# Ordering of the Vector-engine combine steps against the Scalar-engine snapshots in the seven-product pair loop, in a two-layer conv/retention kernel

A Trainium2 kernel in raw Bass, reviewed for correctness before it was run.

## The reference

~~~python
import jax, jax.numpy as jnp
from jax import lax
import numpy as np
D_MODEL = 1024
BATCH = 1
SEQ = 1024
DEPTH = 2
DEC_BATCH = 1
DEC_SEQ = 64
PAST_LEN = 128
CHUNK = 64
D_CONV = D_MODEL
CONV_W = 3
RET_HEADS = 4
RET_DK = D_MODEL // 8
RET_DV = D_MODEL // 4
D_QK = RET_HEADS * RET_DK
D_RV = RET_HEADS * RET_DV
IN_SIZES = (D_CONV, D_CONV, D_CONV, D_CONV, D_QK, D_QK, D_RV, D_RV, D_MODEL, D_MODEL)
D_IN = sum(IN_SIZES)
ROPE_BASE = 10000.0
EPS = 1e-6
kernel_name = "gated_shortconv_retention_stream_step"
def rmsnorm(x, g):
    xf = x.astype(jnp.float32)
    y = xf * lax.rsqrt(jnp.mean(xf * xf, axis=-1, keepdims=True) + EPS)
    return (y * g.astype(jnp.float32)).astype(x.dtype)
def head_norm(o):
    return o * lax.rsqrt(jnp.mean(o * o, axis=-1, keepdims=True) + EPS)
def rotary(x, pos):
    half = RET_DK // 2
    inv = 1.0 / (ROPE_BASE ** (jnp.arange(half, dtype=jnp.float32) / half))
    ang = pos.astype(jnp.float32)[:, None] * inv[None, :]
    cos = jnp.cos(ang)[None, :, None, :]
    sin = jnp.sin(ang)[None, :, None, :]
    xf = x.astype(jnp.float32)
    x1, x2 = xf[..., :half], xf[..., half:]
    return jnp.concatenate([x1 * cos - x2 * sin, x1 * sin + x2 * cos], axis=-1)
def retention_chunk(q, k, v, s_prev, log_gamma):
    L = q.shape[2]
    idx = jnp.arange(L, dtype=jnp.float32)
    rel = idx[:, None] - idx[None, :]
    lg = log_gamma[:, None, None]
    decay = jnp.where(rel >= 0, jnp.exp(lg * jnp.maximum(rel, 0.0)), 0.0)
    scores = jnp.einsum('bhid,bhjd->bhij', q, k) * decay[None]
    o = jnp.einsum('bhij,bhjv->bhiv', scores, v)
    q_dec = jnp.exp(log_gamma[:, None] * (idx + 1.0))[None, :, :, None]
    o = o + jnp.einsum('bhid,bhdv->bhiv', q, s_prev) * q_dec
    k_dec = jnp.exp(log_gamma[:, None] * (L - 1.0 - idx))[None, :, :, None]
    s_new = (jnp.exp(log_gamma * L)[None, :, None, None] * s_prev
             + jnp.einsum('bhjd,bhjv->bhdv', k * k_dec, v))
    return o, s_new
def retention(q, k, v, s_prev, log_gamma):
    Bn, T = q.shape[0], q.shape[1]
    q, k, v = (a.transpose(0, 2, 1, 3) for a in (q, k, v))
    if T <= CHUNK:
        o, s = retention_chunk(q, k, v, s_prev, log_gamma)
    else:
        n = T // CHUNK
        def to_chunks(a):
            return a.reshape(Bn, RET_HEADS, n, CHUNK, a.shape[-1]).transpose(2, 0, 1, 3, 4)
        def body(s, qkv):
            qc, kc, vc = qkv
            oc, s_next = retention_chunk(qc, kc, vc, s, log_gamma)
            return s_next, oc
        s, oc = lax.scan(body, s_prev, (to_chunks(q), to_chunks(k), to_chunks(v)))
        o = oc.transpose(1, 2, 0, 3, 4).reshape(Bn, RET_HEADS, T, RET_DV)
    return o.transpose(0, 2, 1, 3), s
def mixer_layer(x, conv_buf, s_prev, pos, g, w_in, conv_w, w_a, w_r, w_o, log_gamma):
    Bn, T, _ = x.shape
    h = rmsnorm(x, g)
    p = h @ w_in
    split_at = np.cumsum(IN_SIZES)[:-1].tolist()
    hc, b, c, z_a, q, k, v, z_r, g_a, g_r = jnp.split(p, split_at, axis=-1)
    u = c * hc
    u_pad = jnp.concatenate([conv_buf.astype(u.dtype), u], axis=1)
    conv = (conv_w[0] * u_pad[:, 0:T] + conv_w[1] * u_pad[:, 1:T + 1]
            + conv_w[2] * u_pad[:, 2:T + 2])
    a = ((b * conv) * jax.nn.silu(z_a)) @ w_a
    new_buf = u_pad[:, -(CONV_W - 1):]
    qr = rotary(q.reshape(Bn, T, RET_HEADS, RET_DK), pos)
    kr = rotary(k.reshape(Bn, T, RET_HEADS, RET_DK), pos) * (RET_DK ** -0.5)
    vr = v.reshape(Bn, T, RET_HEADS, RET_DV).astype(jnp.float32)
    o, s_new = retention(qr, kr, vr, s_prev.astype(jnp.float32), log_gamma)
    o = head_norm(o).astype(x.dtype).reshape(Bn, T, D_RV)
    r = (o * jax.nn.silu(z_r)) @ w_r
    merged = jax.nn.sigmoid(g_a) * a + jax.nn.sigmoid(g_r) * r
    return x + merged @ w_o, new_buf, s_new
def setup_inputs(seed: int = 0) -> dict:
    key = jax.random.key(seed)
    ks = jax.random.split(key, 12)
    f32 = jnp.float32
    x_prompt = jax.random.normal(ks[0], (BATCH, SEQ, D_MODEL), f32)
    x_sample = jax.random.normal(ks[1], (DEC_BATCH, DEC_SEQ, D_MODEL), f32)
    state_conv = jax.random.normal(ks[2], (DEPTH, DEC_BATCH, CONV_W - 1, D_CONV), f32)
    state_ret = 0.5 * jax.random.normal(ks[3], (DEPTH, DEC_BATCH, RET_HEADS, RET_DK, RET_DV), f32)
    norm_g = 1.0 + 0.02 * jax.random.normal(ks[4], (DEPTH, D_MODEL), f32)
    w_in = jax.random.normal(ks[5], (DEPTH, D_MODEL, D_IN), f32) * D_MODEL ** -0.5
    conv_w = jax.random.normal(ks[6], (DEPTH, CONV_W, D_CONV), f32) * CONV_W ** -0.5
    w_a = jax.random.normal(ks[7], (DEPTH, D_CONV, D_MODEL), f32) * D_CONV ** -0.5
    w_r = jax.random.normal(ks[8], (DEPTH, D_RV, D_MODEL), f32) * D_RV ** -0.5
    w_o = jax.random.normal(ks[9], (DEPTH, D_MODEL, D_MODEL), f32) * D_MODEL ** -0.5
    final_g = 1.0 + 0.02 * jax.random.normal(ks[10], (D_MODEL,), f32)
    return {"x_prompt": x_prompt, "x_sample": x_sample, "state_conv": state_conv,
            "state_ret": state_ret, "norm_g": norm_g, "w_in": w_in, "conv_w": conv_w,
            "w_a": w_a, "w_r": w_r, "w_o": w_o, "final_g": final_g}
def reference(x_prompt, x_sample, state_conv, state_ret, norm_g, w_in, conv_w, w_a, w_r, w_o, final_g):
    log_gamma = jnp.log(1.0 - 2.0 ** (-5.0 - jnp.arange(RET_HEADS, dtype=jnp.float32)))
    Bp, Tp = x_prompt.shape[0], x_prompt.shape[1]
    Ts = x_sample.shape[1]
    pos_p = jnp.arange(Tp, dtype=jnp.int32)
    pos_s = PAST_LEN + jnp.arange(Ts, dtype=jnp.int32)
    buf_p0 = jnp.zeros((Bp, CONV_W - 1, D_CONV), x_prompt.dtype)
    s_p0 = jnp.zeros((Bp, RET_HEADS, RET_DK, RET_DV), jnp.float32)
    xp, xs = x_prompt, x_sample
    conv_p, ret_p, conv_s, ret_s = [], [], [], []
    for l in range(DEPTH):
        xp, bp, sp = mixer_layer(xp, buf_p0, s_p0, pos_p, norm_g[l], w_in[l], conv_w[l],
                                 w_a[l], w_r[l], w_o[l], log_gamma)
        xs, bs, ss = mixer_layer(xs, state_conv[l], state_ret[l], pos_s, norm_g[l], w_in[l],
                                 conv_w[l], w_a[l], w_r[l], w_o[l], log_gamma)
        conv_p.append(bp)
        ret_p.append(sp)
        conv_s.append(bs)
        ret_s.append(ss)
    y_prompt = rmsnorm(xp, final_g)
    y_sample = rmsnorm(xs, final_g)
    return (y_prompt, y_sample, jnp.stack(conv_p), jnp.stack(ret_p), jnp.stack(conv_s), jnp.stack(ret_s))
_drawn_inputs = setup_inputs
def setup_inputs(seed=0):
    import zlib
    import numpy as np
    out = dict(_drawn_inputs(seed))
    spreads = {}
    factors = {}
    for name, (base, spread) in spreads.items():
        noise = np.random.default_rng([zlib.crc32(name.encode()), seed]).standard_normal(out[name].shape)
        drawn = base * np.exp(spread * noise) if base else spread * noise
        out[name] = __import__('jax').numpy.asarray(drawn.astype(out[name].dtype))
    for name, factor in factors.items():
        out[name] = (out[name] * factor).astype(out[name].dtype)
    return out
~~~

## The kernel before

This version failed with a data race:

~~~text
PsumBankConflict: PSUM bank conflict (core 0): DVE READ(ps) and the earlier Activation READ(ps) both use PSUM bank 0, partitions 0-31, and nothing orders them: the earlier instruction is Activation instruction #78 and engine DVE is only synchronized with Activation instructions through #77. Two engines may not access one 2048-byte PSUM bank within the same 32-partition quadrant at the same time, reads included and whether or not their bytes overlap (here partitions 0-127 on Activation and 0-127 on DVE): the bank is one single-ported RAM per partition and the hardware does not arbitrate. On trn2 the NEFF runs to completion and NRT reports TRAINIUM_NC_ERROR_TYPE_PSUM_COLLISION (NRT_EXEC_COMPLETED_WITH_ERR, code 1004), a colliding read can return corrupted data and a colliding Activation or DVE write is mostly dropped; measured for every pairing of a PE write, an Activation read or write and a DVE read or write in one block, clean across quadrants and across banks. Order the two with a semaphore wait, or put them on different banks. (neuron-cc's scheduler fences such pairs, in a pass concourse does not run; Tile serializes the accesses to each PSUM bank.)
Prior Instruction I-3180 : ACT Activation wait:S[t_added]>=16 out=[dt.float32@snap3_178_set:[[544, 128], [1, 544]]] in=[dt.float32@ps_set:[[4096, 128], [512, 2], [1, 272]], 0, 1, 0] func=ActivationFunctionType.Copy  update:S[snapped]++1
[cut]
~~~

Parts that the change does not touch are left out, as marked.

~~~python
import concourse.bass as bass
from concourse import mybir
from contextlib import ExitStack
F32 = mybir.dt.float32
F32R = mybir.dt.float32r
BF16 = mybir.dt.bfloat16
ALU = mybir.AluOpType
ACT = mybir.ActivationFunctionType
P = 128
D = 1024
KT = D // P
SEQ, DEC, PAST = 1024, 64, 128
LAYERS = 2
HEADS, DK, DV = 4, 128, 256
CHUNK = 128
NCH = SEQ // CHUNK
SAMP = SEQ
TAIL = SAMP + DEC
COLS = TAIL
U_SAMP = SEQ + 2
BANK = 512
HALF = COLS // 2
PART = HALF // 2
THIRD = 364
LAST = COLS - 2 * THIRD
EPS = 1e-6
Y_POOL = (2, 5)
Y_DVE = (0, 1, 3, 4, 6, 7, 8)
HC, B_, C_, ZA, Q_, K_, V_, ZR, GA, GR = 0, 1024, 2048, 3072, 4096, 4608, 5120, 6144, 7168, 8192
MASK, KDEC, KDECS, OA_, OB_, G128, G64 = 0, 128, 129, 130, 131, 132, 133
NHC = 134
PG, PW, PS = 0, 16, 64
NPAR = 96
PAIRS = [(kind, m) for m in range(KT) for kind in "AB"] + [(kind, h) for h in range(HEADS) for kind in "VZK"] \
    + [("G", m) for m in range(1, KT)]
NP = len(PAIRS)
U_G, U_A, U_R, U_O, NU = 0, 2, 10, 18, 26
M1, M2, M5, M6, M3, M7, M4 = range(7)
B11, B21, T1_, T2_, B22, T3_, T4_ = range(7)
REGION = (0, 2, 4, 0, 4, 0, 6)
FRESH = (True, True, True, False, False, False, True)
# ... lines 42 to 64 left out
STORES_BEFORE, STORED_AT = [], {}
# ... lines 66 to 71 left out
STORES = tuple(_count)
DVE_OUTS = [sum(len(stores_of(i)) for i in range(n) if PAIRS[i][0] != "G") for n in range(NP + 1)]
ACT_OUTS = [2 + sum(len(stores_of(i)) for i in range(n) if PAIRS[i][0] == "G") for n in range(NP + 1)]
def pair_count(l, n):
    return l * ((NP + 1 - n % 2) // 2) + n // 2 + 1
def build(nc, x_prompt, x_sample, state_conv, state_ret, norm_g, w_in, conv_w, w_a, w_r, w_o, final_g,
          rope_c, head_c, ident_c, y_prompt, y_sample, conv_p, ret_p, conv_s, ret_s, x_keep):
    with ExitStack() as ctx:
        kept = {what: nc.dram_tensor(what + "_keep", (n, P, COLS), F32, kind="Internal").ap()
# ... lines 81 to 92 left out
        TILE = COLS * 4
        QUAD = 4 * TILE
# ... lines 95 to 108 left out
        E = [place(f"e{b}", [P, COLS], F32, offset=QB12 + b * TILE) for b in range(4)]
# ... lines 110 to 126 left out
        U = place("U", [P, COLS + 8], F32)
# ... lines 128 to 130 left out
        XB = (X0, X1)
# ... lines 132 to 158 left out
        I = ident[:, :]
# ... lines 160 to 172 left out
        S = place("S", [P, NCH + 2, DV], F32, offset=e)
# ... lines 174 to 180 left out
        K = place("K", [P, NCH + 1, DK], F32, offset=e)
# ... lines 182 to 184 left out
        ps = ctx.enter_context(nc.psum_tensor("ps", [P, 8, BANK], F32))
# ... lines 186 to 195 left out
        G_BANKS = ((0, 1, 2, 6), (3, 4, 5, 7))
# ... lines 197 to 208 left out
        def sem(name):
            return ctx.enter_context(nc.semaphore(name))
# ... lines 211 to 221 left out
        s_added, s_high, s_low_pool, s_low_dve = sem("s_added"), sem("s_high"), sem("s_low_pool"), sem("s_low_dve")
        product_done, snapped, combined = sem("product_done"), sem("snapped"), sem("combined")
        e_stored = [sem(f"e_stored{b}") for b in range(4)]
        g0_stored = [sem(f"g0_stored{b}") for b in range(2)]
# ... lines 226 to 267 left out
        C_X, C_S, NC_ = 0, 1, 2
# ... lines 269 to 591 left out
        def _(act):
# ... lines 593 to 650 left out
            def take(l, n, i):
# ... lines 652 to 655 left out
                if n == 0:
                    act.wait_ge(t_added, 16 * (l + 1))
                do(parts(snap[i][:, :]), region((0, 4, 0, 0)[i]), ACT.Copy).then_inc(snapped, 1)
            def swap(l, n, j):
                g = l * NP + n
# ... lines 661 to 689 left out
                t = l * KT + m
                act.wait_ge(unit_done, l * NU + U_A + m + 1)
                if t:
                    act.wait_ge(a_stored, 16 * t)
                if m == 0:
                    act.wait_ge(out_dve, (l + 1) * DVE_OUTS[NP])
                for psum, cols in slot_pieces(0):
                    i = do(cols(a_out), psum, ACT.Copy)
                i.then_inc(a_taken, 1)
            def squares(n, part, rows, c0, srcs):
                for j, src in enumerate(srcs):
                    i = do(junk[j][0:rows, :], src, ACT.Square, accum_out=sums[0:rows, c0 + j:c0 + j + 1])
                i.then_inc(o_squared, 1)
            def high_o(l, k):
                act.wait_ge(o_loaded[k], 16 * (l + 1))
                do(o[k][0][:, :], o[k][2][:, :], ACT.Copy).then_inc(o_high, 1)
            def high_m(l, m):
                act.wait_ge(merged_sum, l * KT + m + 1)
                if m == KT // 2:
                    act.wait_ge(states_stored, 32 * HEADS * (l + 1))
                do(merged[m][0][:, :], gate_in[m % 2][:, :], ACT.Copy).then_inc(m_high, 1)
            for l in range(LAYERS):
                if l == 0:
                    for k in range(KT):
                        high_h(0, k, x[:, k, :])
                copy_rstd(l)
                scale_xs(l, 0)
                scale_xs(l, 1)
                high_t(l, 0)
                high_t(l, 1)
                gate_first(l, 0)
                high_w(l, 0, M1)
                scale_xs(l, 2)
                high_w(l, 0, M2)
                high_t(l, 2)
                scale_xs(l, 3)
                high_w(l, 0, M5)
                high_w(l, 0, M6)
                high_t(l, 3)
                gate_first(l, 1)
                high_w(l, 0, M3)
                high_w(l, 0, M7)
                high_w(l, 0, M4)
                for n in range(NP):
                    more = n + 1 < NP
                    if n and PAIRS[n - 1][0] != "A":
                        finish(l, n - 1)
                    take(l, n, 0)
                    if more:
                        high_w(l, n + 1, M1)
                    if n and PAIRS[n - 1][0] == "A":
                        finish(l, n - 1)
                    if more:
                        high_w(l, n + 1, M2)
                    take(l, n, 1)
                    if more:
                        high_w(l, n + 1, M5)
                    take(l, n, 2)
                    if more:
                        high_w(l, n + 1, M6)
                        high_w(l, n + 1, M3)
                    else:
                        high_prod(l, 0)
                        high_prod(l, 1)
                    if PAIRS[n][0] == "K":
                        swap(l, n, 0)
                    take(l, n, 3)
                    if more:
                        high_w(l, n + 1, M7)
                        high_w(l, n + 1, M4)
                    else:
                        for k in range(2, 5):
                            high_prod(l, k)
                finish(l, NP - 1)
                for h in range(HEADS):
                    hn = l * HEADS + h
                    if h:
                        act.wait_ge(b_done, (hn - 1) * NB + S_O + 1)
                        squares(hn - 1, 2, P, 4, [by_value(sm_b)[:, c, :] for c in range(4)])
                    act.wait_ge(a_done, hn * NA + A_K + 1)
                    act.wait_ge(hc_loaded, 16 * (l + 1))
                    do(K_hi[:, :, :], by_chunk(sm_a), ACT.Identity, scale=hc[:, h, KDEC:KDEC + 1]).then_inc(k_high, 1)
                    if h == 0:
                        for k in range(5, KT):
                            high_prod(l, k)
                    act.wait_ge(a_done, hn * NA + A_V0 + 1)
                    do(V_hi[h % 2][:, :, 0:P], by_chunk(sm_a), ACT.Copy).then_inc(v_high, 1)
                    take_a(l, 2 * h)
                    act.wait_ge(decayed_ready, hn + 1)
                    if h == 0:
                        for b in (2, 3):
                            act.wait_ge(e_stored[b], 16 * (l + 1) * STORES[b])
                    do(Pr_hi[:, :, :], decayed[:, :, :], ACT.Copy).then_inc(pr_high, 1)
                    act.wait_ge(b_done, hn * NB + S_V1 + 1)
                    do(V_hi[h % 2][:, :, P:DV], by_chunk(sm_b), ACT.Copy).then_inc(v_high, 1)
                    act.wait_ge(c_done, hn * NC_ + C_X + 1)
                    do(K[0:DEC, NCH, :], k_s, ACT.Identity, scale=hc[0:DEC, h, KDECS:KDECS + 1])
                    do(V[h % 2][0:DEC, NCH, :], v_s, ACT.Copy).then_inc(sample_copied, 1)
                    act.wait_ge(c_done, hn * NC_ + C_S + 1)
                    squares(hn, 0, DEC, 8, [out_s])
                    act.wait_ge(a_done, hn * NA + A_O + 1)
                    squares(hn, 1, P, 0, [by_value(sm_a)[:, c, :] for c in range(4)])
                    take_a(l, 2 * h + 1)
                for k in range(2):
                    high_o(l, k)
                act.wait_ge(b_done, (l * HEADS + HEADS - 1) * NB + S_O + 1)
                squares(l * HEADS + HEADS - 1, 2, P, 4, [by_value(sm_b)[:, c, :] for c in range(4)])
                for k in range(2, 6):
                    high_o(l, k)
                for v in range(2):
                    act.wait_ge(b_free, 5 * (l * HEADS + HEADS - 1) + 4 + v)
                    do(o[6 + v][0][:, :], o_out[v][:, :], ACT.Copy).then_inc(o_high, 1)
                for m in range(KT):
                    high_m(l, m)
                for m in range(KT):
                    act.wait_ge(o_taken, l * KT + m + 1)
                    src = XB[m % 2] if l < LAYERS - 1 else x_end[:, m, :]
                    if l < LAYERS - 1:
                        high_h(l + 1, m, src)
                    if m == 0:
                        act.wait_ge(m_ready, l * KT + KT)
                        do(acc[:, :], src, ACT.Square).then_inc(squared, 1)
                    elif m < KT - 1:
                        act.wait_ge(ssq_added, l * (KT - 1) + m - 1)
                        do(sq[:, :], src, ACT.Square).then_inc(squared, 1)
            act.wait_ge(norm_power, LAYERS + 1)
            for c in Y_POOL:
                act.wait_ge(y_turned, c + 1)
                a = 2 * BANK * (c % 3)
                do(y_rows[:, c, :], psf[:, a:a + D], ACT.Copy, scale=power[:, c:c + 1]).then_inc(y_scaled, 1)
        @block.vector
        def _(dve):
            V_ = nc.vector
            tt, stt = V_.tensor_tensor, V_.scalar_tensor_tensor
            wrote = [0]
            def done(i):
                i.then_inc(dve_wrote, 1)
                wrote[0] += 1
                return wrote[0]
            def after(n):
                dve.wait_ge(dve_wrote, n)
            V_.memset(means[:, :], 1.0).then_inc(set_once, 1)
            for c in (1, 3, 5, 7, NCH):
                dve.wait_ge(rows_turned, c + 1)
                a, n = chunk_cols(c)
                b = 3 * BANK * (c % 2)
                V_.tensor_copy(x[:, :, a:a + n], psf[:, b:b + KT * n].rearrange("p (k n) -> p k n", k=KT)).then_inc(x_cols_dve, 1)
            dve.wait_ge(rows_squared, NCH + 1)
            dve.wait_ge(set_once, 1)
            V_.tensor_scalar(means[:, 0:NCH], sums[:, 0:NCH], 1.0 / D, EPS, ALU.mult, ALU.add)
            V_.tensor_scalar(means[0:DEC, 8:9], sums[0:DEC, 8:9], 1.0 / D, EPS, ALU.mult, ALU.add).then_inc(mean_ready, 1)
            dve.wait_ge(params_ready, 1)
            V_.memset(U[:, 0:2], 0.0).then_inc(set_once, 1)
            dve.wait_ge(x_cols_act, 4)
            dve.wait_ge(x_cols_dve, 5)
            def low_h(l, k, src):
                scale = par[:, PG + l * KT + k:PG + l * KT + k + 1]
                for half, i in enumerate((B11, "B12") if k < 4 else (B21, B22)):
                    dve.wait_ge(act_high, 2 * (l * KT + k) + half + 1)
                    r = stt(t_lo[i][:, k % 4, :], src[:, half * HALF:(half + 1) * HALF], scale,
                            t_hi[i][:, k % 4, :].bitcast(F32), ALU.mult, ALU.subtract)
                r.then_inc(act_ready, 1)
            def norm_means(l):
                dve.wait_ge(norm_summed, l + 1)
                V_.tensor_scalar(means[:, 0:NCH], ps[:, 3, 0:NCH], 1.0 / D, EPS, ALU.mult, ALU.add)
                d = done(V_.tensor_scalar(means[0:DEC, 8:9], ps[0:DEC, 3, 8:9], 1.0 / D, EPS, ALU.mult, ALU.add))
                after(d)
                stt(means[:, 0:NCH], ps[:, 3, 16:16 + NCH], 1.0 / D, means[:, 0:NCH], ALU.mult, ALU.add)
                stt(means[0:DEC, 8:9], ps[0:DEC, 3, 24:25], 1.0 / D, means[0:DEC, 8:9], ALU.mult, ALU.add).then_inc(mean_ready, 1)
            def norm_diag(k):
                dve.wait_ge(norm_power, k + 1)
                if k:
                    dve.wait_ge(x_stored[KT - 2], 16 * (k + 1))
                tt(X0[:, 0:SEQ].rearrange("p (c n) -> p c n", n=P), I[:, None, :].to_broadcast([P, NCH, P]),
                   power[:, 0:NCH, None].to_broadcast([P, NCH, P]), ALU.mult)
                V_.tensor_scalar(X0[0:DEC, SAMP:TAIL], I[0:DEC, 0:DEC], power[0:DEC, 8:9], None, ALU.mult).then_inc(diag_ready, 1)
            def low_t(l, k):
                dve.wait_ge(t_added, 16 * l + 4 * k + 4)
                for order, i in enumerate((T1_, T3_, T2_, T4_)):
                    dve.wait_ge(t_high, 16 * l + 4 * k + order + 1)
                    r = tt(t_lo[i][:, k, :], t_raw[i][:, k, :], t_hi[i][:, k, :].bitcast(F32), ALU.subtract)
                r.then_inc(t_ready, 1)
            def gate_first(l, j):
                dve.wait_ge(unit_done, l * NU + U_G + j + 1)
                dve.wait_ge(rstd_copied, 2 * (l + 1))
                if j == 1 and l:
                    dve.wait_ge(x_stored[KT - 1], 16 * (l + 1))
                b0, b3 = G_BANKS[j][0], G_BANKS[j][3]
                tt(parts(XB[j][:, 0:3 * PART]), ps[:, b0:b0 + 3, 0:PART], parts(rs[:, 0:3 * PART]), ALU.mult)
                i = tt(XB[j][:, 3 * PART:COLS], ps[:, b3, 0:PART], rs[:, 3 * PART:COLS], ALU.mult)
                i.then_inc(g_scaled, 1)
            def low_w(l, n, j):
                g = l * NP + n
                dve.wait_ge(s_high, 7 * g + j + 1)
                src = w_pair[n % 2][:, 1, 4:8, :] if j == M4 else (sA if j == M3 else sB)[:, :, :]
                tt(s_lo[j][:, :, :], src, s_hi[j][:, :, :].bitcast(F32), ALU.subtract).then_inc(s_low_dve, 1)
            def combine(l, n, q):
                g = l * NP + n
                b = pair_buffers(n)[(0, 0, 1, 1)[q]]
                dve.wait_ge(product_done, 7 * g + (M2, M3, M7, M4)[q] + 1)
                dve.wait_ge(snapped, 4 * g + (1, 3, 2, 4)[q])
                dve.wait_ge(e_stored[b], 16 * (l * STORES[b] + STORES_BEFORE[n][b]))
                out = E[b][:, 0:HALF] if q in (0, 3) else E[b][:, HALF:COLS]
                psum, kept_part = region((2, 4, 0, 6)[q]), parts(snap[(0, 2, 1, 3)[q]][:, :])
                if q < 3:
                    tt(parts(out), psum, kept_part, ALU.add).then_inc(combined, 1)
                else:
                    tt(parts(out), kept_part, psum, ALU.subtract).then_inc(combined, 1)
            def tap(w, back):
                for out, u, n in ((0, 2, SEQ), (SAMP, 2 + U_SAMP, DEC)):
                    i = stt(X1[:, out:out + n], U[:, u - back:u - back + n], par[:, w:w + 1], X1[:, out:out + n], ALU.mult, ALU.add)
                return i
            def conv_input(l, n):
                g, m = l * NP + n, PAIRS[n][1]
                dve.wait_ge(combined, 4 * g + 4)
                dve.wait_ge(rstd_copied, 2 * (l + 1))
                tt(E[0][:, :], E[0][:, :], rs[:, :], ALU.mult)
                d = done(tt(E[1][:, :], E[1][:, :], rs[:, :], ALU.mult))
                if m == 0:
                    for j in range(2):
                        dve.wait_ge(g0_stored[j], 16 * (l + 1))
                    dve.wait_ge(conv_stored, 64 * l)
                    dve.wait_ge(set_once, 2)
                after(d)
                tt(U[:, 2:2 + SEQ], E[0][:, 0:SEQ], E[1][:, 0:SEQ], ALU.mult)
                d = done(tt(U[:, 2 + U_SAMP:2 + U_SAMP + DEC], E[0][:, SAMP:TAIL], E[1][:, SAMP:TAIL], ALU.mult))
                after(d)
                V_.tensor_copy(conv_keep[:, 0, :, m], U[:, SEQ:2 + SEQ])
                V_.tensor_copy(conv_keep[:, 1, :, m], U[:, U_SAMP + DEC:2 + U_SAMP + DEC]).then_inc(conv_kept, 1)
                s = PS + l * 16 + m
                V_.tensor_copy(U[:, 2 + SEQ:3 + SEQ], par[:, s:s + 1])
                V_.tensor_copy(U[:, 3 + SEQ:4 + SEQ], par[:, s + 8:s + 9]).then_inc(u_ready, 1)
            def conv_taps(l, n):
                m = PAIRS[n][1]
                dve.wait_ge(conv_first, l * KT + m + 1)
                dve.wait_ge(u_ready, l * KT + m + 1)
                after(done(tap(PW + l * 24 + 8 + m, 1)))
                return done(tap(PW + l * 24 + m, 2))
            taps_done = [0]
            def finish(l, n):
                kind, m = PAIRS[n]
                g, t = l * NP + n, l * KT + m
                dve.wait_ge(combined, 4 * g + 4)
                if kind == "B":
                    tt(E[3][:, :], E[3][:, :], rs[:, :], ALU.mult).then_inc(za_scaled, 1)
                    after(taps_done[0])
                    after(done(tt(E[2][:, :], E[2][:, :], X1, ALU.mult)))
                    tt(E[2][:, :], E[2][:, :], rs[:, :], ALU.mult)
                    dve.wait_ge(za_gate, t + 1)
                    after(done(tt(E[3][:, :], E[3][:, :], E[1][:, :], ALU.mult)))
                    tt(E[3][:, :], E[3][:, :], E[2][:, :], ALU.mult).then_inc(out_dve, 1)
                elif kind == "V":
                    for b in range(2):
                        tt(E[b][:, :], E[b][:, :], rs[:, :], ALU.mult).then_inc(out_dve, 1)
                elif kind == "Z":
                    for b in (2, 3):
                        tt(E[b][:, :], E[b][:, :], rs[:, :], ALU.mult).then_inc(z_scaled, 1)
                    for j in range(2):
                        dve.wait_ge(z_gate, 2 * (l * HEADS + m) + j + 1)
                        dve.wait_ge(z_scaled, 2 * (l * HEADS + m) + j + 1)
                        tt(E[2 + j][:, :], E[2 + j][:, :], XB[1 - j], ALU.mult).then_inc(out_dve, 1)
                elif kind == "K":
                    dve.wait_ge(rope_loaded, 32 * (l * HEADS + m + 1))
                    for j in range(2):
                        d = done(tt(XB[j], XB[j], rs[:, :], ALU.mult))
                    after(d)
                    for j in range(2):
                        dve.wait_ge(swapped, 4 * (l * HEADS + m) + 2 * j + 2)
                        scale = (DK ** -0.5, 1.0)[j]
                        stt(E[j][:, :], E[j][:, :], scale, XB[0], ALU.mult, ALU.mult)
                        d = done(stt(E[2 + j][:, :], E[2 + j][:, :], scale, XB[1], ALU.mult, ALU.mult))
                        after(d)
                        tt(E[2 + j][:, :], E[j][:, :], E[2 + j][:, :], ALU.add).then_inc(out_dve, 1)
                elif kind == "G":
                    for b in pair_buffers(n):
                        tt(E[b][:, :], E[b][:, :], rs[:, :], ALU.mult).then_inc(g_scaled, 1)
            def low_prod(l, k):
                dve.wait_ge(prod_high, l * KT + k + 1)
                tt(prod[k][1][:, :], prod[k][2][:, :], prod[k][0][:, :].bitcast(F32), ALU.subtract).then_inc(prod_ready, 1)
            def gate_a(l, m):
                t = l * KT + m
                dve.wait_ge(a_taken, t + 1)
                dve.wait_ge(ga_loaded, 16 * (t + 1))
                tt(a_out, a_out, X0, ALU.mult).then_inc(a_gated, 1)
            def mean(hn, part, rows, c0, count):
                h = hn % HEADS
                dve.wait_ge(o_squared, 3 * hn + part + 1)
                V_.tensor_scalar(means[0:rows, c0:c0 + count], sums[0:rows, c0:c0 + count], hc[0:rows, h, OA_:OA_ + 1],
                                 EPS, ALU.mult, ALU.add).then_inc(o_mean, 1)
            def normalise(hn, part, rows, c0, count, src):
                h = hn % HEADS
                dve.wait_ge(o_power, 3 * hn + part + 1)
                d = done(V_.tensor_scalar(rstds[0:rows, c0:c0 + count], power[0:rows, c0:c0 + count], hc[0:rows, h, OB_:OB_ + 1],
                                          None, ALU.mult))
                after(d)
                i = tt(V[h % 2][0:rows, c0:c0 + count, :], src, rstds[0:rows, c0:c0 + count, None].to_broadcast([rows, count, DV]), ALU.mult)
                i.then_inc((c_free, a_free, b_free)[part], 1)
            def gate_o(hn):
                l, h = divmod(hn, HEADS)
                dve.wait_ge(z_loaded, 32 * (hn + 1))
                if h:
                    dve.wait_ge(o_stored, 32 * (l * (HEADS - 1) + h))
                elif l:
                    dve.wait_ge(o_stored, 32 * l * (HEADS - 1))
                dve.wait_ge(b_done, hn * NB + S_OS + 1)
                for v in range(2):
                    i = tt(o_out[v][:, SAMP:TAIL], o_s[:, v, :], z[v][:, SAMP:TAIL], ALU.mult)
                i.then_inc(b_free, 1)
                for v in range(2):
                    dve.wait_ge(b_done, hn * NB + S_O0 + v + 1)
                    i = tt(o_out[v][:, 0:SEQ], sm_b, z[v][:, 0:SEQ], ALU.mult)
                    i.then_inc(b_free, 1)
            def scan(l, h, c, last):
                small = by_value((sm_a, sm_b)[c // 4])
                if c == 0:
                    i = V_.tensor_copy(S[:, 0, :], small[:, 0, :])
                else:
                    i = stt(S[:, c, :], S[:, c - 1, :], hc[:, h, G128:G128 + 1], small[:, c % 4, :], ALU.mult, ALU.add)
                return i
            def low_o(l, k, src):
                dve.wait_ge(o_high, l * KT + k + 1)
                tt(o[k][1][:, :], src, o[k][0][:, :].bitcast(F32), ALU.subtract).then_inc(o_ready, 1)
            for l in range(LAYERS):
                if l == 0:
                    for k in range(KT):
                        low_h(0, k, x[:, k, :])
                norm_diag(l)
                low_t(l, 0)
                gate_first(l, 0)
                low_t(l, 1)
                low_t(l, 2)
                low_t(l, 3)
                gate_first(l, 1)
                for j in (M3, M7, M4):
                    low_w(l, 0, j)
                for n in range(NP):
                    more = n + 1 < NP
                    if n and PAIRS[n - 1][0] == "A":
                        conv_input(l, n - 1)
                        combine(l, n, 0)
                        taps_done[0] = conv_taps(l, n - 1)
                    else:
                        if n:
                            finish(l, n - 1)
                        combine(l, n, 0)
                    combine(l, n, 1)
                    if more:
                        low_w(l, n + 1, M3)
                    combine(l, n, 2)
                    if more:
                        low_w(l, n + 1, M7)
                    combine(l, n, 3)
                    if more:
                        low_w(l, n + 1, M4)
                finish(l, NP - 1)
                for h in range(HEADS):
                    hn = l * HEADS + h
                    if h:
                        mean(hn - 1, 2, P, 4, 4)
                        gate_a(l, 2 * h - 1)
                        normalise(hn - 1, 2, P, 4, 4, by_value(sm_b))
                    else:
                        for k in range(5):
                            low_prod(l, k)
                        for b in (2, 3):
                            dve.wait_ge(e_stored[b], 16 * (l + 1) * STORES[b])
                        dve.wait_ge(hc_loaded, 16 * (l + 1))
                    dve.wait_ge(k_high, hn + 1)
                    stt(K_lo[:, :, :], by_chunk(sm_a), hc[:, h, KDEC:KDEC + 1], K_hi[:, :, :].bitcast(F32),
                        ALU.mult, ALU.subtract).then_inc(a_free, 1)
                    if h == 0:
                        for k in range(5, KT):
                            low_prod(l, k)
                    dve.wait_ge(v_high, 2 * hn + 1)
                    tt(V_lo[:, :, 0:P], by_chunk(sm_a), V_hi[h % 2][:, :, 0:P].bitcast(F32), ALU.subtract).then_inc(a_free, 1)
                    if h:
                        gate_o(hn - 1)
                    dve.wait_ge(b_done, hn * NB + S_SC + 1)
                    tt(decayed[:, :, :], by_chunk(sm_b), hc[:, h, None, MASK:MASK + CHUNK].to_broadcast([P, NCH, CHUNK]),
                       ALU.mult).then_inc(decayed_ready, 1)
                    dve.wait_ge(pr_high, hn + 1)
                    tt(Pr_lo[:, :, :], decayed[:, :, :], Pr_hi[:, :, :].bitcast(F32), ALU.subtract).then_inc(pr_ready, 1)
                    dve.wait_ge(v_high, 2 * hn + 2)
                    tt(V_lo[:, :, P:DV], by_chunk(sm_b), V_hi[h % 2][:, :, P:DV].bitcast(F32), ALU.subtract).then_inc(b_free, 1)
                    dve.wait_ge(sample_copied, hn + 1)
                    tt(Pr[0:DEC, NCH, 0:DEC], score_s, hc[0:DEC, h, MASK:MASK + DEC], ALU.mult).then_inc(c_free, 1)
                    gate_a(l, 2 * h)
                    dve.wait_ge(states_stored, 32 * hn)
                    for c in range(NCH):
                        if c % 4 == 0:
                            dve.wait_ge((a_done, b_done)[c // 4], hn * (NA, NB)[c // 4] + (A_KV, S_KV)[c // 4] + 1)
                        i = scan(l, h, c, c % 4 == 3)
                        i.then_inc(scanned, 1)
                        dve.wait_ge(scanned, hn * NCH + c + 1)
                    dve.wait_ge(c_done, hn * NC_ + C_S + 1)
                    dve.wait_ge(state_loaded, 16 * (hn + 1))
                    stt(S[:, NCH, :], S[:, NCH + 1, :], hc[:, h, G64:G64 + 1], kv_s, ALU.mult, ALU.add).then_inc(sample_state, 1)
                    mean(hn, 0, DEC, 8, 1)
                    normalise(hn, 0, DEC, 8, 1, out_s[:, None, :])
                    mean(hn, 1, P, 0, 4)
                    normalise(hn, 1, P, 0, 4, by_value(sm_a))
# ... lines 1091 to 1142 left out
        def _(pe):
# ... lines 1144 to 1200 left out
            def pair(l, n):
# ... lines 1202 to 1204 left out
                if g:
                    pe.wait_ge(combined, 4 * g - 1)
                    pe.wait_ge(snapped, 4 * g)
                pe.wait_ge(s_low_pool, 4 * g + 1)
                product(l, n, M1)
# ... lines 1210 to 1216 left out
                pe.wait_ge(s_low_pool, 4 * g + 4)
                pe.wait_ge(snapped, 4 * g + 1)
                product(l, n, M6)
                pe.wait_ge(s_low_dve, 3 * g + 1)
                pe.wait_ge(snapped, 4 * g + 2)
                product(l, n, M3)
                pe.wait_ge(s_low_dve, 3 * g + 2)
                pe.wait_ge(snapped, 4 * g + 3)
                product(l, n, M7)
                pe.wait_ge(s_low_dve, 3 * g + 3)
# ... lines 1227 to 1312 left out
            for l in range(LAYERS):
# ... lines 1314 to 1319 left out
                for h in range(HEADS):
                    hn = l * HEADS + h
                    for step in range(2 * KT):
# ... lines 1323 to 1346 left out
                        if k == 0:
# ... lines 1348 to 1350 left out
                            else:
                                pe.wait_ge(combined, 4 * last + 3)
                                pe.wait_ge(snapped, 4 * last + 4)
                        pe.wait_ge(prod_ready, l * KT + k + 1)
                        row_tile(u, 0, k, prod)
# ... lines 1356 to 1400 left out
_INS = ["x_prompt", "x_sample", "state_conv", "state_ret", "norm_g", "w_in", "conv_w", "w_a", "w_r", "w_o", "final_g"]
_OUTS = [(1, SEQ, D), (1, DEC, D), (LAYERS, 1, 2, D), (LAYERS, 1, HEADS, DK, DV),
# ... lines 1403 to 1426 left out
def kernel(**inputs):
# ... lines 1428 to 1433 left out
    for name in _INS:
        a = _np.ascontiguousarray(inputs[name])
        arrays[f"in_{name}_dram"] = a
        args.append(nc.dram_tensor(f"in_{name}_dram", a.shape, _mybir.dt.from_np(a.dtype), kind="ExternalInput").ap())
    for name, a in shape_constants(_np).items():
        arrays[name] = a
        args.append(nc.dram_tensor(name, a.shape, _mybir.dt.from_np(a.dtype), kind="ExternalInput").ap())
    for i, shape in enumerate(_OUTS):
        args.append(nc.dram_tensor(f"out_{i}_dram", shape, _mybir.dt.float32, kind="ExternalOutput").ap())
    args.append(nc.dram_tensor("x_keep", (P, KT, COLS), _mybir.dt.float32, kind="Internal").ap())
# ... lines 1444 to 1447 left out
~~~

## The change

Each pair of projection tiles is computed by seven block products that share four two-bank PSUM regions, with partial sums accumulated in place. ScalarE snapshots the intermediate sums into SBUF, and VectorE combines each snapshot with a PSUM region to form the four output quarters. The revision makes the third combine wait for the pair's last snapshot, so that VectorE reads banks 0-1 only after ScalarE has finished with them. The arithmetic and layout stay as they were.

~~~diff
--- before.py
+++ after.py
@@ -886,9 +886,9 @@
             def combine(l, n, q):
                 g = l * NP + n
                 b = pair_buffers(n)[(0, 0, 1, 1)[q]]
                 dve.wait_ge(product_done, 7 * g + (M2, M3, M7, M4)[q] + 1)
-                dve.wait_ge(snapped, 4 * g + (1, 3, 2, 4)[q])
+                dve.wait_ge(snapped, 4 * g + (1, 3, 4, 4)[q])
                 dve.wait_ge(e_stored[b], 16 * (l * STORES[b] + STORES_BEFORE[n][b]))
                 out = E[b][:, 0:HALF] if q in (0, 3) else E[b][:, HALF:COLS]
                 psum, kept_part = region((2, 4, 0, 6)[q]), parts(snap[(0, 2, 1, 3)[q]][:, :])
                 if q < 3:
~~~

## The check

The check is the build for the chip, then a run in the instruction-level simulator with its race detector on. The run must end, and the outputs must be finite and agree with the reference within bounds. The ways it can end:

A. it passes
B. a data race: two accesses to the same memory (SBUF, PSUM or DRAM) that nothing orders, a PSUM bank conflict among them
C. a semaphore race: a wait that different increments can meet, or an increment or clear that is not ordered with a wait and can change what the wait sees
D. deadlock or hang: instructions wait on each other for ever, whether the build finds the cycle, the simulator stops, or the run times out
E. NaN or inf turns up in an output or on the way
F. wrong values: finite, but they differ from the reference by more than the check allows
G. a read of memory that was never written or still holds another tile's data, or an access out of bounds
H. the build refuses the kernel: no space, an operand or instruction that the hardware rules do not allow, or a check of the builder such as low-precision accumulation
I. the chip stops the program with an error

## The review, before the run

**The reported conflict.** `REGION = (0, 2, 4, 0, 4, 0, 6)` accumulates M1, M6 and M7 in region 0. After M7, ScalarE's `take(l, n, 3)` copies region 0 to `snap[3]`, and `combine(l, n, 2)` adds region 0 to `snap[1]`. The old wait of 4g+2 covered only the data dependency on `snap[1]`. With `(1, 3, 4, 4)[q]`, combine 2 waits for 4g+4, which is the increment of take 3. That pair is now ordered.

**Other bank pairs in the loop.**
- Combine 0 reads region 2, which ScalarE never reads.
- Combine 1 reads region 4 after `snapped` reaches 4g+3. Take 1, the only ScalarE reader of region 4, is the second increment.
- Combine 3 reads region 6 alone.
- PE holds M6, M3 and M7 behind `snapped` 4g+1, 4g+2 and 4g+3.
- The next M1 waits for `combined` 4g-1 and `snapped` 4g, so both readers of region 0 have finished.
- The next M4 waits for `s_low_dve` 3g+3, which DVE issues after the previous combine 3.

**Algebra.** The four results are M1+M2, (M5+M3)+(M1+M6), (M1+M6+M7)+M5 and (M1+M6+M7)-M4. These are the correct Winograd quarters, and the E halves match them.

**Deadlock from the later wait.** Take 3 needs M7 of pair n. M7 needs `s_low_dve` 3g+2, issued one DVE iteration earlier (before the loop for n = 0), and take 2. Between take 2 and take 3 ScalarE runs `high_w` for n+1, `high_prod`, or `swap(l, n, 0)` for K pairs. Swap 0 needs `E[0]`, complete after combines 0 and 1, so a wait of 4g+2 there is safe. A wait of 4g+3 or more would close a cycle. Those lines are not shown, but nothing in the data asks for more. The change only adds an ordering, so it cannot create a new race.

**What the first error hid.** The old run stopped at pair 0 of layer 0, so the rest of this version had not been checked. The same pattern, two engines released by one PE count with only data dependencies enforced, has to be sought in the head stage.
- `sm_a` and `sm_b`: `K_lo` waits on `k_high`, both `V_lo` steps wait on `v_high`, and `normalise` follows `o_squared`. ScalarE reads first and DVE second, so these are safe.
- `score_s` waits for `sample_copied`, so it follows ScalarE's `k_s` and `v_s` reads.
- `out_s` and `kv_s` are not closed. ScalarE runs `act.wait_ge(c_done, hn * NC_ + C_S + 1)` and then `squares(hn, 0, DEC, 8, [out_s])`. DVE waits for the same `c_done` count and `state_loaded`, then reads `kv_s` in `stt(S[:, NCH, :], ..., kv_s, ...)`. Its first wait on `o_squared` is in `mean(hn, 0, ...)`, after that read. ScalarE does not wait for `sample_state`.

The bank budget suggests that these two share a bank. `sm_a` and `sm_b` hold 1024 fp32 columns each, so two banks each. The row slot holds 1088 columns in pieces of 364, 364 and 360, so three banks. One of the eight remains for the c area. `out_s` (256) and `kv_s` (256) fill its 512 columns exactly, and both lie on partitions 0-63. The Trainium skill's PSUM page states that two engines reading one bank and quadrant collide even on disjoint columns. The placement lines are not shown, so this is inference, but no visible wait orders the two reads.

**Rest.** In the final rows ScalarE uses banks 4-5 and DVE uses banks 0-3. DVE's row 8 uses banks 4-5 later, so PE's rewrite of those banks has to come between. No shape or dtype changes. The added wait does not alter values.

**Least trusted place:** the `out_s` / `kv_s` reads after `C_S`.

A 0.38, B 0.49, C 0.02, D 0.05, E 0.01, F 0.02, G 0.01, H 0.01, I 0.01

Forecast: B.

## The result

The version failed with a data race.

~~~text
RaceCondition: Single-core race (core 0)
WRITE(e1_75) without proper synchronization with prior op READ(e1_75) which is DVE instruction #333, but this WRITE is only synchronized with DVE instructions through #332.
Prior Instruction I-6940 : DVE TensorTensor wait:S[dve_wrote]>=52 out=[dt.float32@e3_77_set:[[1088, 128], [1, 1088]]] in=[dt.float32@e1_75_set:[[1088, 128], [1, 1088]], dt.float32@e3_77_set:[[1088, 128], [1, 1088]]] op=AluOpType.add  update:S[out_dve]++1
Current Instruction I-6954 : DVE TensorTensor wait:S[e_stored1]>=16 out=[dt.float32@e1_75_set+544:[[1088, 128], [1, 544]]] in=[dt.float32@ps_set:[[4096, 128], [512, 2], [1, 272]], dt.float32@snap1_176_set:[[544, 128], [1, 544]]] op=AluOpType.add  update:S[combined]++1
~~~

## The repair

A later version passed the same check. Against the failing version:

~~~diff
--- before.py
+++ after.py
@@ -691,18 +691,19 @@
                 act.wait_ge(unit_done, l * NU + U_A + m + 1)
                 if t:
                     act.wait_ge(a_stored, 16 * t)
                 if m == 0:
                     act.wait_ge(out_dve, (l + 1) * DVE_OUTS[NP])
                 for psum, cols in slot_pieces(0):
                     i = do(cols(a_out), psum, ACT.Copy)
                 i.then_inc(a_taken, 1)
             def squares(n, part, rows, c0, srcs):
+                act.wait_ge(o_squared, 3 * n + part)
                 for j, src in enumerate(srcs):
                     i = do(junk[j][0:rows, :], src, ACT.Square, accum_out=sums[0:rows, c0 + j:c0 + j + 1])
                 i.then_inc(o_squared, 1)
             def high_o(l, k):
                 act.wait_ge(o_loaded[k], 16 * (l + 1))
                 do(o[k][0][:, :], o[k][2][:, :], ACT.Copy).then_inc(o_high, 1)
             def high_m(l, m):
                 act.wait_ge(merged_sum, l * KT + m + 1)
                 if m == KT // 2:
@@ -883,18 +884,19 @@
                 dve.wait_ge(s_high, 7 * g + j + 1)
                 src = w_pair[n % 2][:, 1, 4:8, :] if j == M4 else (sA if j == M3 else sB)[:, :, :]
                 tt(s_lo[j][:, :, :], src, s_hi[j][:, :, :].bitcast(F32), ALU.subtract).then_inc(s_low_dve, 1)
             def combine(l, n, q):
                 g = l * NP + n
                 b = pair_buffers(n)[(0, 0, 1, 1)[q]]
                 dve.wait_ge(product_done, 7 * g + (M2, M3, M7, M4)[q] + 1)
                 dve.wait_ge(snapped, 4 * g + (1, 3, 4, 4)[q])
                 dve.wait_ge(e_stored[b], 16 * (l * STORES[b] + STORES_BEFORE[n][b]))
+                dve.wait_ge(out_dve, l * DVE_OUTS[NP] + DVE_OUTS[n])
                 out = E[b][:, 0:HALF] if q in (0, 3) else E[b][:, HALF:COLS]
                 psum, kept_part = region((2, 4, 0, 6)[q]), parts(snap[(0, 2, 1, 3)[q]][:, :])
                 if q < 3:
                     tt(parts(out), psum, kept_part, ALU.add).then_inc(combined, 1)
                 else:
                     tt(parts(out), kept_part, psum, ALU.subtract).then_inc(combined, 1)
             def tap(w, back):
                 for out, u, n in ((0, 2, SEQ), (SAMP, 2 + U_SAMP, DEC)):
                     i = stt(X1[:, out:out + n], U[:, u - back:u - back + n], par[:, w:w + 1], X1[:, out:out + n], ALU.mult, ALU.add)
@@ -1075,19 +1077,19 @@
                     tt(Pr[0:DEC, NCH, 0:DEC], score_s, hc[0:DEC, h, MASK:MASK + DEC], ALU.mult).then_inc(c_free, 1)
                     gate_a(l, 2 * h)
                     dve.wait_ge(states_stored, 32 * hn)
                     for c in range(NCH):
                         if c % 4 == 0:
                             dve.wait_ge((a_done, b_done)[c // 4], hn * (NA, NB)[c // 4] + (A_KV, S_KV)[c // 4] + 1)
                         i = scan(l, h, c, c % 4 == 3)
                         i.then_inc(scanned, 1)
                         dve.wait_ge(scanned, hn * NCH + c + 1)
-                    dve.wait_ge(c_done, hn * NC_ + C_S + 1)
+                    dve.wait_ge(o_squared, 3 * hn + 1)
                     dve.wait_ge(state_loaded, 16 * (hn + 1))
                     stt(S[:, NCH, :], S[:, NCH + 1, :], hc[:, h, G64:G64 + 1], kv_s, ALU.mult, ALU.add).then_inc(sample_state, 1)
                     mean(hn, 0, DEC, 8, 1)
                     normalise(hn, 0, DEC, 8, 1, out_s[:, None, :])
                     mean(hn, 1, P, 0, 4)
                     normalise(hn, 1, P, 0, 4, by_value(sm_a))
                 hn = l * HEADS + HEADS - 1
                 for k in range(2):
                     low_o(l, k, o[k][2][:, :])
~~~

## Which parts matter

Each of these was run through the same check:

- only the part of the repair at lines 700 to 700 (from `for j, src in enumerate(srcs):`) of the failing version: failed with a data race, as before
- only the part of the repair at lines 892 to 892 (from `out = E[b][:, 0:HALF] if q in (0, 3) else E[b][:, HALF:COLS]`) of the failing version: failed with a data race ("PsumBankConflict: PSUM bank conflict (core 0): DVE READ(ps) and the earlier Activation READ(ps) both use PSUM bank 5, partitions 0-31, and nothing orders them: the earlier instruction is Activation instruction #526 and engine DVE is only synchronized with Activation instructions through #525. Two engines may not access one 2048-byte PSUM bank within the same 32-partition quadrant at the same time, reads included and whether or not their bytes overlap (here partitions 0-63 on Activation and 0-127 on DVE): the bank is one single-ported RAM per partition an")
- only the part of the repair at lines 1084 to 1084 (from `dve.wait_ge(c_done, hn * NC_ + C_S + 1)`) of the failing version: failed with a data race, as before
- the repair without its part at lines 700 to 700 (from `for j, src in enumerate(srcs):`) of the failing version: failed with a data race ("RaceCondition: Single-core race (core 0) / WRITE(junk0_209) without proper synchronization with prior op WRITE(junk0_209) which is Activation instruction #526, but this WRITE is only synchronized with Activation instructions through #525. / Prior Instruction I-4439 : ACT Activation wait:S[c_done]>=2 out=[dt.bfloat16@junk0_209_set:[[256, 64], [1, 256]], dt.float32@sums_198_set+8:[[9, 64], [1, 1]]] in=[dt.float32@ps_set+2816:[[4096, 64], [1, 256]], 0, 1, 0] func=ActivationFunctionType.Square  update:S[o_squared]++1")
- the repair without its part at lines 892 to 892 (from `out = E[b][:, 0:HALF] if q in (0, 3) else E[b][:, HALF:COLS]`) of the failing version: failed with a data race, as before
- the repair without its part at lines 1084 to 1084 (from `dve.wait_ge(c_done, hn * NC_ + C_S + 1)`) of the failing version: failed with a data race ("PsumBankConflict: PSUM bank conflict (core 0): DVE READ(ps) and the earlier Activation READ(ps) both use PSUM bank 5, partitions 0-31, and nothing orders them: the earlier instruction is Activation instruction #526 and engine DVE is only synchronized with Activation instructions through #525. Two engines may not access one 2048-byte PSUM bank within the same 32-partition quadrant at the same time, reads included and whether or not their bytes overlap (here partitions 0-63 on Activation and 0-127 on DVE): the bank is one single-ported RAM per partition an")

## Why

**The fault.** The prior instruction adds `e1` and `e3` into `e3`, waits for `dve_wrote` >= 52 and increments `out_dve`. In `finish`, kind `"K"`, that is the `j = 1` trip of `tt(E[2 + j][:, :], E[j][:, :], E[2 + j][:, :], ALU.add).then_inc(out_dve, 1)`.

The count of `done` calls places it. In layer 0 each A pair makes four and each B pair two, so eight of each give 48. V and Z pairs make none. The first K pair makes two for `XB` (50), then one per `j` (51, 52). The add is therefore in `finish` of pair 18, K of head 0, called at the start of iteration 19.

Pair 19 is V of head 1. By `finish`, a V pair lives in `E[0]` and `E[1]`. Its `combine` with q = 2 writes `E[1][:, HALF:COLS]` from region 0 and `snap[1]`, which matches `e1_75_set+544` and `snap1_176`. The two accesses are a read of `E[1]` and a later overwrite of it on the same engine, and no semaphore orders them.

**Why no existing wait covers it.**
- `after(52)` covers the instruction before the add (#332). It also covers the `j = 0` add that reads `E[0]`, so q = 0 and q = 1 are clean. The `j = 1` add (#333) comes after it.
- `e_stored[1]` needs only 16, one earlier store of `e1`. The K pair's results are in `E[2]` and `E[3]`, so no store of `e1` follows its last read there.
- `product_done` leads back through PE to `combined` 4g-1 and `s_low_dve` of the pair. VectorE issued all of these in iteration 18, before this `finish`.
- `snapped`, including the new 4g+4, did not carry #333 either, by the tool's message.

The edit did not create this. The old wait of 4g+2 was weaker. The edit removed the bank 0 conflict, and the run then went on to an older gap.

**The repair.** `dve.wait_ge(out_dve, l * DVE_OUTS[NP] + DVE_OUTS[n])` in `combine` removes this fault. By the increments in `finish`, pairs 0 to 18 give 8 (B) + 2 (V) + 2 (Z) + 2 (K) = 14, and the fourteenth is the increment on #333 itself. The reader has then completed, so this is a real ordering and does not merely silence the check.

The runs agree. With this line alone, the `e1` race is gone and a bank 5 conflict appears. Without it, the version fails as before.

**The other two lines** have nothing to do with the reported message. Each closes a fault behind it, and the repair fails without either.
- `dve.wait_ge(o_squared, 3 * hn + 1)` replaces the `c_done` wait before `kv_s` is read. It puts VectorE after ScalarE's `out_s` squares, which read bank 5 (2816 = 5 × 512 + 256).
- `act.wait_ge(o_squared, 3 * n + part)` in `squares` orders successive writes of `junk` on ScalarE. Without it the check reports `WRITE(junk0_209)`.

**Not settled.** `pair_buffers`, `stores_of` and ScalarE's `finish` are not printed. The buffers and the count of 14 are read from VectorE's `finish`; the buffers agree with the message, and the count agrees with the runs.

## On a chip

Harm from the reported `e1` race looks unlikely on a chip, though it was not run there: by the code two combines and a `low_w` stand between the read and the overwrite, and the Trainium skill's page "VectorE: DVE Perf Modes" says the next op does not start until the pipe empties, though one that is not held starts earlier; its measured same-engine hazard is read-after-write and goes away with one intervening op. The bank 5 conflict behind it is different: the checker's own text says such a collision ends with code 1004 and can corrupt the read.

## The review in hindsight

The letter was right, but the place was not the first to fail. The review's least trusted place, `out_s` against `kv_s`, is a real fault: it is the bank 5 conflict that appears once the `e1` race is removed, and the third hunk of the repair is the ordering the review found missing. One detail there was wrong: it put both reads on partitions 0-63, while VectorE's covers 0-127. The conclusion does not depend on it.

The step that missed the first failure is: "The same pattern, two engines released by one PE count with only data dependencies enforced, has to be sought in the head stage." That search was right as far as it went and found the bank 5 conflict, but it took the remaining risk to be cross-engine and in PSUM. The E buffers came up in the algebra ("the E halves match them") and in the deadlock argument, but no reader of E was set against the next writer.

The visible code showed the gap. VectorE guards many of its own dependencies with `done` and `after`, but the last add of kind `"K"` reads `E[1]` and increments only `out_dve`, which VectorE never waits for in the printed lines. The next pair's `combine` waits for `product_done`, `snapped` and `e_stored[b]`, and a K pair's increments of `out_dve` belong to `E[2]` and `E[3]`.

## What to carry to other kernels

When a fix removes the first reported race, check the rest of the kernel as if it had never been checked: here three further unordered pairs lay behind one wait. For each reused buffer, list its last reader as well as its last store, and include readers on the engine that will overwrite it. A "stored" semaphore covers only the reads that the store is ordered after; a read that no store follows must be covered by some other wait or an explicit drain.
